# Placement of the next block's row transposes within an expert period on TensorE, ScalarE and VectorE, and the order of bias adds and gathers on the GpSimd queue

A Trainium2 kernel in raw Bass, reviewed for correctness before it was run.

## The reference

~~~python
import jax, jax.numpy as jnp
from jax import lax
import numpy as np
D_MODEL = 1024
BATCH = 1
SEQ = 512
DEPTH = 1
DEC_BATCH = 8
DEC_SEQ = 4
PAST_LEN = 1024
PAGE_SIZE = 128
HEAD_DIM = 64
N_Q_HEADS = 8
N_KV_HEADS = 2
Q_PER_KV = N_Q_HEADS // N_KV_HEADS
WINDOW = 128
ATTN_BLOCK = 128
ATTN_WIDTH = N_Q_HEADS * HEAD_DIM
KV_WIDTH = N_KV_HEADS * HEAD_DIM
CONV_WIDTH = D_MODEL // 4
CONV_K = 3
N_MEM = 256
N_MEM_HEADS = 4
MEM_WIDTH = N_MEM_HEADS * HEAD_DIM
MIX_WIDTH = ATTN_WIDTH + CONV_WIDTH + MEM_WIDTH
IN_WIDTH = ATTN_WIDTH + 2 * KV_WIDTH + 3 * CONV_WIDTH + MEM_WIDTH
N_EXPERTS = 32
TOP_K = 4
D_FF = D_MODEL
SWIGLU_LIMIT = 7.0
SWIGLU_ALPHA = 1.702
MOE_BLOCK = 128
EPS = 1e-5
ATTN_SCALE = HEAD_DIM ** -0.5
kernel_name = "hybrid_swa_shortconv_memxattn_moe_step"
def _rms_f32(x):
    xf = x.astype(jnp.float32)
    return xf * lax.rsqrt(jnp.mean(xf * xf, axis=-1, keepdims=True) + EPS)
def rmsnorm(x, g):
    return (_rms_f32(x) * g.astype(jnp.float32)).astype(x.dtype)
def group_norm_concat(parts, g):
    y = jnp.concatenate([_rms_f32(p) for p in parts], axis=-1) * g.astype(jnp.float32)
    return y.astype(parts[0].dtype)
def alibi_slopes(n):
    return 2.0 ** (-8.0 * jnp.arange(1, n + 1, dtype=jnp.float32) / n)
def sink_attend(s, sinks, v, eq):
    sink_b = sinks[:, :, None, None]
    m = jnp.maximum(jnp.max(s, axis=-1, keepdims=True), sink_b)
    p = jnp.exp(s - m)
    denom = jnp.sum(p, axis=-1, keepdims=True) + jnp.exp(sink_b - m)
    return jnp.einsum(eq, (p / denom).astype(v.dtype), v)
def swa_prompt(q, k, v, sinks, slopes):
    B, S = q.shape[0], q.shape[1]
    L = ATTN_BLOCK
    nb = S // L
    qb = q.reshape(B, nb, L, N_KV_HEADS, Q_PER_KV, HEAD_DIM)
    kb = k.reshape(B, nb, L, N_KV_HEADS, HEAD_DIM)
    vb = v.reshape(B, nb, L, N_KV_HEADS, HEAD_DIM)
    pad = ((0, 0), (1, 0), (0, 0), (0, 0), (0, 0))
    kk = jnp.concatenate([jnp.pad(kb, pad)[:, :-1], kb], axis=2)
    vv = jnp.concatenate([jnp.pad(vb, pad)[:, :-1], vb], axis=2)
    dist = (L + jnp.arange(L))[:, None] - jnp.arange(2 * L)[None, :]
    key_pos = jnp.arange(nb)[:, None] * L - L + jnp.arange(2 * L)[None, :]
    mask = ((dist >= 0) & (dist < WINDOW))[None] & (key_pos >= 0)[:, None, :]
    s = jnp.einsum('bnqkgd,bnskd->bnkgqs', qb, kk).astype(jnp.float32) * ATTN_SCALE
    s = s - slopes[:, :, None, None] * dist.astype(jnp.float32)
    s = jnp.where(mask[None, :, None, None], s, -jnp.inf)
    out = sink_attend(s, sinks, vv, 'bnkgqs,bnskd->bnqkgd')
    return out.reshape(B, S, ATTN_WIDTH)
def swa_decode(q, k_all, v_all, sinks, slopes):
    B, T = q.shape[0], q.shape[1]
    W = k_all.shape[1] - T
    dist = (W + jnp.arange(T))[:, None] - jnp.arange(W + T)[None, :]
    mask = (dist >= 0) & (dist < WINDOW)
    s = jnp.einsum('btkgd,bskd->bkgts', q, k_all).astype(jnp.float32) * ATTN_SCALE
    s = s - slopes[:, :, None, None] * dist.astype(jnp.float32)
    s = jnp.where(mask[None, None, None], s, -jnp.inf)
    out = sink_attend(s, sinks, v_all, 'bkgts,bskd->btkgd')
    return out.reshape(B, T, ATTN_WIDTH)
def mem_kv(mem, g_mem_norm, w_mem_kv):
    B, M, _ = mem.shape
    kv = rmsnorm(mem, g_mem_norm) @ w_mem_kv
    mk, mv = jnp.split(kv, 2, axis=-1)
    return (mk.reshape(B, M, N_MEM_HEADS, HEAD_DIM), mv.reshape(B, M, N_MEM_HEADS, HEAD_DIM))
def mem_attend(q, mk, mv):
    B, T = q.shape[0], q.shape[1]
    s = jnp.einsum('bthd,bmhd->bhtm', q, mk).astype(jnp.float32) * ATTN_SCALE
    w = jax.nn.softmax(s, axis=-1).astype(q.dtype)
    return jnp.einsum('bhtm,bmhd->bthd', w, mv).reshape(B, T, MEM_WIDTH)
def moe(x, w_router, b_router, w_gate_up, b_gate_up, w_down, b_down):
    N, D = x.shape
    logits = (x @ w_router).astype(jnp.float32) + b_router.astype(jnp.float32)
    top_v, top_e = lax.top_k(logits, TOP_K)
    gates = jax.nn.softmax(top_v, axis=-1)
    NK = N * TOP_K
    flat_e = top_e.reshape(NK)
    flat_tok = jnp.arange(NK, dtype=jnp.int32) // TOP_K
    order = jnp.argsort(flat_e)
    sorted_e = flat_e[order]
    counts = jnp.bincount(flat_e, length=N_EXPERTS)
    starts = jnp.cumsum(counts) - counts
    padded = (counts + MOE_BLOCK - 1) // MOE_BLOCK * MOE_BLOCK
    pad_ends = jnp.cumsum(padded)
    pad_starts = pad_ends - padded
    dest_sorted = pad_starts[sorted_e] + jnp.arange(NK, dtype=jnp.int32) - starts[sorted_e]
    n_blocks = -(-NK // MOE_BLOCK) + N_EXPERTS
    rows = n_blocks * MOE_BLOCK
    row_tok = jnp.zeros((rows,), jnp.int32).at[dest_sorted].set(flat_tok[order])
    block_e = jnp.minimum(jnp.searchsorted(pad_ends, jnp.arange(n_blocks) * MOE_BLOCK, side='right'), N_EXPERTS - 1)
    xs = x[row_tok].reshape(n_blocks, MOE_BLOCK, D)
    def expert_block(args):
        xb, e = args
        h = xb @ w_gate_up[e] + b_gate_up[e]
        gate = jnp.minimum(h[:, 0::2], SWIGLU_LIMIT)
        up = jnp.clip(h[:, 1::2], -SWIGLU_LIMIT, SWIGLU_LIMIT)
        glu = gate * jax.nn.sigmoid(gate * SWIGLU_ALPHA)
        return ((up + 1.0) * glu) @ w_down[e] + b_down[e]
    outs = lax.map(expert_block, (xs, block_e)).reshape(rows, D)
    dest = jnp.zeros((NK,), jnp.int32).at[order].set(dest_sorted)
    picked = outs[dest].reshape(N, TOP_K, D)
    return jnp.sum(picked * gates[..., None].astype(x.dtype), axis=1)
def layer(x, mk, mv, win_k, win_v, conv_prev, g_attn_norm, w_in, conv_w, attn_sinks, g_mix_out, w_out,
          g_ffn_norm, w_router, b_router, w_gate_up, b_gate_up, w_down, b_down):
    B, T, _ = x.shape
    xn = rmsnorm(x, g_attn_norm)
    z = xn @ w_in
    c0 = ATTN_WIDTH
    c1 = c0 + KV_WIDTH
    c2 = c1 + KV_WIDTH
    c3 = c2 + CONV_WIDTH
    c4 = c3 + CONV_WIDTH
    c5 = c4 + CONV_WIDTH
    q, k, v, cb, cc, cv, mq = jnp.split(z, [c0, c1, c2, c3, c4, c5], axis=-1)
    q = q.reshape(B, T, N_KV_HEADS, Q_PER_KV, HEAD_DIM)
    k = k.reshape(B, T, N_KV_HEADS, HEAD_DIM)
    v = v.reshape(B, T, N_KV_HEADS, HEAD_DIM)
    slopes = alibi_slopes(N_Q_HEADS).reshape(N_KV_HEADS, Q_PER_KV)
    sinks = attn_sinks.astype(jnp.float32).reshape(N_KV_HEADS, Q_PER_KV)
    if win_k is None:
        attn = swa_prompt(q, k, v, sinks, slopes)
        k_all, v_all, keep = k, v, WINDOW
        conv_prev = jnp.zeros((B, CONV_K - 1, CONV_WIDTH), x.dtype)
    else:
        k_all = jnp.concatenate([win_k, k], axis=1)
        v_all = jnp.concatenate([win_v, v], axis=1)
        attn = swa_decode(q, k_all, v_all, sinks, slopes)
        keep = win_k.shape[1]
    new_wk = k_all[:, -keep:]
    new_wv = v_all[:, -keep:]
    u_all = jnp.concatenate([conv_prev, cc * cv], axis=1)
    conv_y = conv_w[0] * u_all[:, 0:T]
    for j in range(1, CONV_K):
        conv_y = conv_y + conv_w[j] * u_all[:, j:j + T]
    conv_out = cb * conv_y
    new_conv = u_all[:, -(CONV_K - 1):]
    cross = mem_attend(mq.reshape(B, T, N_MEM_HEADS, HEAD_DIM), mk, mv)
    mix = group_norm_concat([attn, conv_out, cross], g_mix_out)
    h = x + mix @ w_out
    hn = rmsnorm(h, g_ffn_norm).reshape(B * T, D_MODEL)
    y = h + moe(hn, w_router, b_router, w_gate_up, b_gate_up, w_down, b_down).reshape(B, T, D_MODEL)
    return y, new_wk, new_wv, new_conv
def setup_inputs(seed: int = 0) -> dict:
    key = jax.random.key(seed)
    ks = jax.random.split(key, 24)
    f32 = jnp.float32
    win_len = min(WINDOW, PAST_LEN)
    def nrm(k, shape, scale):
        return jax.random.normal(k, shape, f32) * scale
    return {
        'x_prompt': nrm(ks[0], (BATCH, SEQ, D_MODEL), 1.0),
        'x_sample': nrm(ks[1], (DEC_BATCH, DEC_SEQ, D_MODEL), 1.0),
        'mem_prompt': nrm(ks[2], (BATCH, N_MEM, D_MODEL), 1.0),
        'cache_win_k': nrm(ks[3], (DEPTH, DEC_BATCH, win_len, N_KV_HEADS, HEAD_DIM), 1.0),
        'cache_win_v': nrm(ks[4], (DEPTH, DEC_BATCH, win_len, N_KV_HEADS, HEAD_DIM), 1.0),
        'state_conv': nrm(ks[5], (DEPTH, DEC_BATCH, CONV_K - 1, CONV_WIDTH), 1.0),
        'cache_mem_k': nrm(ks[6], (DEPTH, DEC_BATCH, N_MEM, N_MEM_HEADS, HEAD_DIM), 1.0),
        'cache_mem_v': nrm(ks[7], (DEPTH, DEC_BATCH, N_MEM, N_MEM_HEADS, HEAD_DIM), 1.0),
        'g_attn_norm': 1.0 + nrm(ks[8], (DEPTH, D_MODEL), 0.01),
        'w_in': nrm(ks[9], (DEPTH, D_MODEL, IN_WIDTH), D_MODEL ** -0.5),
        'conv_w': nrm(ks[10], (DEPTH, CONV_K, CONV_WIDTH), CONV_K ** -0.5),
        'attn_sinks': nrm(ks[11], (DEPTH, N_Q_HEADS), 0.5),
        'g_mem_norm': 1.0 + nrm(ks[12], (DEPTH, D_MODEL), 0.01),
        'w_mem_kv': nrm(ks[13], (DEPTH, D_MODEL, 2 * MEM_WIDTH), D_MODEL ** -0.5),
        'g_mix_out': 1.0 + nrm(ks[14], (DEPTH, MIX_WIDTH), 0.01),
        'w_out': nrm(ks[15], (DEPTH, MIX_WIDTH, D_MODEL), MIX_WIDTH ** -0.5),
        'g_ffn_norm': 1.0 + nrm(ks[16], (DEPTH, D_MODEL), 0.01),
        'w_router': nrm(ks[17], (DEPTH, D_MODEL, N_EXPERTS), D_MODEL ** -0.5),
        'b_router': nrm(ks[18], (DEPTH, N_EXPERTS), 0.01),
        'w_gate_up': nrm(ks[19], (DEPTH, N_EXPERTS, D_MODEL, 2 * D_FF), D_MODEL ** -0.5),
        'b_gate_up': nrm(ks[20], (DEPTH, N_EXPERTS, 2 * D_FF), 0.01),
        'w_down': nrm(ks[21], (DEPTH, N_EXPERTS, D_FF, D_MODEL), D_FF ** -0.5),
        'b_down': nrm(ks[22], (DEPTH, N_EXPERTS, D_MODEL), 0.01),
        'g_final': 1.0 + nrm(ks[23], (D_MODEL,), 0.01),
    }
def reference(x_prompt, x_sample, mem_prompt, cache_win_k, cache_win_v, state_conv, cache_mem_k, cache_mem_v,
              g_attn_norm, w_in, conv_w, attn_sinks, g_mem_norm, w_mem_kv, g_mix_out, w_out, g_ffn_norm,
              w_router, b_router, w_gate_up, b_gate_up, w_down, b_down, g_final):
    yp, ys = x_prompt, x_sample
    wkp_l, wvp_l, cp_l, mkp_l, mvp_l, wks_l, wvs_l, cs_l = [], [], [], [], [], [], [], []
    for l in range(DEPTH):
        mk_p, mv_p = mem_kv(mem_prompt, g_mem_norm[l], w_mem_kv[l])
        yp, wkp, wvp, cp = layer(yp, mk_p, mv_p, None, None, None,
                                 g_attn_norm[l], w_in[l], conv_w[l], attn_sinks[l], g_mix_out[l], w_out[l],
                                 g_ffn_norm[l], w_router[l], b_router[l], w_gate_up[l], b_gate_up[l],
                                 w_down[l], b_down[l])
        ys, wks, wvs, cs = layer(ys, cache_mem_k[l], cache_mem_v[l], cache_win_k[l], cache_win_v[l], state_conv[l],
                                 g_attn_norm[l], w_in[l], conv_w[l], attn_sinks[l], g_mix_out[l], w_out[l],
                                 g_ffn_norm[l], w_router[l], b_router[l], w_gate_up[l], b_gate_up[l],
                                 w_down[l], b_down[l])
        wkp_l.append(wkp)
        wvp_l.append(wvp)
        cp_l.append(cp)
        mkp_l.append(mk_p)
        mvp_l.append(mv_p)
        wks_l.append(wks)
        wvs_l.append(wvs)
        cs_l.append(cs)
    y_prompt = rmsnorm(yp, g_final)
    y_sample = rmsnorm(ys, g_final)
    return (y_prompt, y_sample,
            jnp.stack(wkp_l), jnp.stack(wvp_l), jnp.stack(cp_l), jnp.stack(mkp_l), jnp.stack(mvp_l),
            jnp.stack(wks_l), jnp.stack(wvs_l), jnp.stack(cs_l))
_drawn_inputs = setup_inputs
def setup_inputs(seed=0):
    import zlib
    import numpy as np
    out = dict(_drawn_inputs(seed))
    spreads = {}
    factors = {'g_mem_norm': 2.885, 'b_gate_up': 8.0, 'b_down': 8.0, 'g_final': 5.795}
    for name, (base, spread) in spreads.items():
        noise = np.random.default_rng([zlib.crc32(name.encode()), seed]).standard_normal(out[name].shape)
        drawn = base * np.exp(spread * noise) if base else spread * noise
        out[name] = __import__('jax').numpy.asarray(drawn.astype(out[name].dtype))
    for name, factor in factors.items():
        out[name] = (out[name] * factor).astype(out[name].dtype)
    return out
~~~

## The kernel before

This version passed the check below.

Parts that the change does not touch are left out, as marked.

~~~python
from contextlib import ExitStack
import numpy as np
import concourse.bass as bass
from concourse import mybir
F32 = mybir.dt.float32
F32R = mybir.dt.float32r
I32 = mybir.dt.int32
U32 = mybir.dt.uint32
ALU = mybir.AluOpType
ACT = mybir.ActivationFunctionType
AX = mybir.AxisListType
P = 128
D = 1024
KD = D // P
NPR, NB, TS = 512, 8, 4
NSM = NB * TS
NT = NPR + NSM
NTT = 5
HD = 64
WIN = 128
NMEM = 256
NE, TOPK = 32, 4
LIMIT, ALPHA = 7.0, 1.702
EPS = 1e-5
SCALE = HD ** -0.5
ROWS = [P, P, P, P, NSM]
HALF = NT // 2
BIG = -1e30
CAP = 104
EXTRA = 20
FROM_TABLE = 10
TOP_KEY = 32768
UB = 4
NCH = 6
CHW = 4096
HALVES = 2 * NCH
HW = CHW // 2
HBUF = 4
NBUF = NCH + HBUF // 2
assert NE % UB == 0 and EXTRA % UB == 0 and HALVES % HBUF == 0
BLOCKS = -(-NT // CAP)
assert EXTRA >= (NT * TOPK) // CAP
_C = {}
# ... lines 44 to 49 left out
NCONST = _n
# ... lines 51 to 82 left out
def build(nc, x_prompt, x_sample, mem_prompt, cache_win_k, cache_win_v, win_kT, mem_kT, cache_mem_v,
# ... lines 84 to 87 left out
    with ctx:
        const_dram = nc.inline_tensor(constants(), name="shape_constants")
        const_dram = const_dram.ap() if hasattr(const_dram, "ap") else const_dram
        hn_tbl = nc.dram_tensor("hn_tbl", (NT, D), F32, kind="Internal").ap()
        y_tbl = nc.dram_tensor("y_tbl", (NT, D), F32, kind="Internal").ap()
        empty_slots = nc.inline_tensor(np.tile(np.array([NT, 0], np.float32), (CAP * NE, 1)), name="empty_slots")
        empty_slots = empty_slots.ap() if hasattr(empty_slots, "ap") else empty_slots
        slot_tbl = nc.dram_tensor("slot_tbl", (CAP * NE, 2), F32, kind="Internal").ap()
        def sb(name, w, dt=F32):
            return ctx.enter_context(nc.sbuf_tensor(name, [P, w], dt))
        sems = {}
        def sem(name):
            if name not in sems:
                sems[name] = ctx.enter_context(nc.semaphore(name))
            return sems[name]
        with nc.sbuf_tensor("ring", [P, NBUF * CHW], F32) as ring:
            pass
        with ExitStack() as over:
            raw_b = [over.enter_context(nc.sbuf_tensor(f"raw{q}", [P, CHW], F32)) for q in range(NCH)]
        with ExitStack() as over:
            for q in range(2):
                over.enter_context(nc.sbuf_tensor(f"under{q}", [P, CHW], F32))
            over.enter_context(nc.sbuf_tensor("under2", [P, 9280 - 2 * CHW], F32))
            xl_t = over.enter_context(nc.sbuf_tensor("xl", [P, KD * NT], F32R))
            over.enter_context(nc.sbuf_tensor("under3", [P, 2 * D], F32))
            wh_t = over.enter_context(nc.sbuf_tensor("wh", [P, D], F32R))
        low_b = [sb(f"low{q}", CHW, F32R) for q in range(NCH)]
        high_b = [sb(f"high{i}", HW, F32R) for i in range(HBUF)]
        with nc.sbuf_tensor("area", [P, 8192 + 13 * NT], F32) as area:
# ... lines 117 to 137 left out
        def view(t, off, shape):
            n = int(np.prod(shape))
            names = " ".join(f"d{i}" for i in range(len(shape)))
            ap = t[:, off:off + n]
# ... lines 142 to 166 left out
        W_OFF = 18432
# ... lines 168 to 186 left out
        def moe_buf(shape):
            v = view(area, a[0], shape)
            a[0] += int(np.prod(shape))
            return v
        xg = moe_buf([2, D])
# ... lines 192 to 199 left out
        NVC = NE + EXTRA + 2
# ... lines 201 to 216 left out
        R_OFF = NCH * CHW + (HBUF - 1) * HW
# ... lines 218 to 232 left out
        ROW_ORDER = (2, 3, 4, 0, 1)
# ... lines 234 to 243 left out
        SENTINEL = 3.0e38
# ... lines 245 to 254 left out
        G_ATTN, G_MEM, G_MIX, CONVW, STATE, G_FFN = 0, 8, 16, 24, 30, 62
        psum = ctx.enter_context(nc.psum_tensor("psum", [P, 8 * 512], F32))
# ... lines 257 to 269 left out
        def counted(n):
            return n if isinstance(n, int) and n < FROM_TABLE else n - (NE - FROM_TABLE)
        def wait(eng, name, value):
            if not isinstance(value, int) or value > 0:
                eng.wait_ge(sem(name), value)
        def split(ap, n):
# ... lines 276 to 278 left out
        Z_ORDER = [8, 0, 1, 2, 3, 13, 6, 7, 9, 11, 10, 12, 4, 5]
        Z_AT = {t: i for i, t in enumerate(Z_ORDER)}
        NZ = len(Z_ORDER)
        UNITS = [("swa", n, 8, 256 if n else P) for n in range(4)] + [("sswa", 0, 2, 160), ("smem", 0, 2, 256)] + \
                [("mem", n, 4, 256) for n in range(4)]
        NU = len(UNITS)
        MEM_UNIT = 6
        PARTS = ((0, 1, 2, 3), (4, 5), (6, 7))
        PART_ORDER = (0, 2, 1)
        NJ = [3] + [5] * 3 + [3] * 6
        JB = [sum(NJ[:i]) for i in range(NU + 1)]
        HALF_UNITS = [1 if kind in ("sswa", "smem") else 2 for kind, n, nh, w in UNITS]
        HB = [sum(HALF_UNITS[:i]) for i in range(NU + 1)]
        S_BANK = [0, 0, 0, 0, 0, 2, 0, 2, 0, 0]
# ... lines 293 to 295 left out
        RING = [("part", 0, 0), ("part", 0, 1), ("ss", 0, 0)] + [("part", 0, x) for x in range(2, 6)]
# ... lines 297 to 302 left out
        RING_AT = {job: i for i, job in enumerate(RING)}
        RING_BANKS = (2, 3, 6, 7)
# ... lines 305 to 325 left out
        N_OUT_STORES = 4 + 2 + 2 * NB + 2
# ... lines 327 to 332 left out
        SEQ = [(0, t) for t in range(2, 10)] + [(1, 0), (1, 1), (0, 10), (0, 11)]
        SEQ_LAST = [(0, t) for t in range(2, 12)] + [(1, 0), (1, 1)]
# ... lines 335 to 343 left out
        def _(sp):
# ... lines 345 to 482 left out
            sp.dma_start(gfin, g_final.rearrange("(a n) -> a n", a=1).broadcast_to([P, D])).then_inc(sem("ld_gf"), 16)
            sp.wait_ge(sem("scattered"), (NE - 1) * 16)
            load_rows()
            store_rows(0)
            with sp.If(flag > 0):
# ... lines 488 to 512 left out
                sp.dma_start(gfin, g_final.rearrange("(a n) -> a n", a=1).broadcast_to([P, D])).then_inc(sem("ld_gf"), 16)
                sp.wait_ge(sem("scattered"), (NE + EXTRA - 1) * 16)
                load_rows()
                store_rows(1)
            sp.wait_ge(sem("st_last"), 16)
        @block.gpsimd
        def _(pool):
# ... lines 520 to 546 left out
            def bias_rows(n, part):
                pool.wait_ge(sem(("ld_vec_bias0", "ld_mck_bias1")[part]), n * 16 + 32)
                if not isinstance(n, int):
                    seen = cst[0:1, 0:NVC * (3 + part)].rearrange("p (e c) -> p e c", c=3 + part)
                    nc.gpsimd.tensor_copy(arrived[0:1, part:part + 1], seen[:, bass.ds(n, 1), 0])
# ... lines 552 to 590 left out
            def table_rows(first, last):
                pool.wait_ge(sem("ld_gffn"), 32)
                pool.wait_ge(sem("slot_rows"), 1)
                pool.reg_add(bound, none, CAP * NE - 1)
                for i in range(first, last):
                    n = ROWS[i // TOPK]
                    nc.gpsimd.indirect_dma_start(
                        slot_tbl[:, :], bass.IndirectOffsetOnAxis(ap=slot_i[0:n, i:i + 1].bitcast(U32), axis=0),
                        slot_row[0:n, i, :], None, bounds_check=bound, oob_is_err=False).then_inc(sem("table"), 16)
            def table_slots(n, k):
                pool.wait_ge(sem("ld_cst"), 32)
                nc.gpsimd.tensor_copy(idx_i[0:CAP, k % UB:k % UB + 1], slot_sb[0:CAP, bass.ds(n, 1), 0])
                nc.gpsimd.tensor_copy(gcol[0:CAP, k % UB:k % UB + 1], slot_sb[0:CAP, bass.ds(n, 1), 1]).then_inc(sem("rv_ready"), 1)
                pool.wait_ge(sem("rv_ready"), n)
            def gather(n, k, table=False):
                if not table:
                    pool.wait_ge(sem("idx_ready"), counted(n) + 1)
                pool.reg_add(bound, none, NT - 1)
                nc.gpsimd.indirect_dma_start(
                    xg[0:CAP, k % 2, :], None, hn_tbl[:, :],
                    bass.IndirectOffsetOnAxis(ap=idx_i[0:CAP, k % UB:k % UB + 1].bitcast(U32), axis=0),
                    bounds_check=bound, oob_is_err=False).then_inc(sem("gathered"), 16)
            def scatter(n, k):
                pool.wait_ge(sem("yrow_ready"), n * 2)
                if isinstance(n, int) and 0 < n <= 3:
                    for j in ((0, 1) if n == 1 else (n,)):
                        pool.wait_ge(sem(f"bias_added{j}"), 16)
                wait(pool, "scattered", n * 16 - 16)
                pool.reg_add(bound, none, NT - 1)
                nc.gpsimd.indirect_dma_start(
                    y_tbl[:, :], bass.IndirectOffsetOnAxis(ap=idx_i[0:CAP, (k - 1) % UB:(k - 1) % UB + 1].bitcast(U32), axis=0),
                    yrow[0:CAP, (k - 1) % 2, :], None,
                    bounds_check=bound, oob_is_err=False, compute_op=ALU.add).then_inc(sem("scattered"), 16)
            def head(m):
                if m:
                    slots(m, 0)
                    gather(m, 0)
                    for part in range(2):
                        bias_rows(m, part)
                slots(m + 1, 1)
                wait(pool, "w_used", (m - 1) * HALVES + 9)
                gather(m + 1, 1)
                if not m:
                    bias_rows(1, 0)
            def period(n, k, last=False, table=False, bare=False, overflow=False):
                old = not (last or table or bare)
                if old:
                    slots(n + 2, k)
                if not isinstance(n, int) or n > 0:
                    scatter(n, k)
                if not last:
                    if overflow:
                        bias_rows(n + 1, 0)
                    bias_rows(n + 1, 1)
                    pool.wait_ge(sem("w_used"), n * HALVES + 9)
                if table:
                    table_slots(n + 2, k + 2)
                if old or table:
                    gather(n + 2, k + 2, table)
                if old and not overflow or table:
                    bias_rows(n + 2, 0)
                if isinstance(n, int) and 0 < n < UB:
                    pool.wait_ge(sem("scattered"), n * 16)
                    add_bias(n + 1)
                if old and isinstance(n, int) and 2 <= n < 7:
                    table_rows(4 * (n - 2), 4 * (n - 1))
            gather(0, 0)
            pool.wait_ge(sem("gates_ready"), 3)
            head(0)
            pool.wait_ge(sem("route_ready"), 1)
            flag = pool.value_load(flag_i[0:1, 0:1], min_val=0, max_val=1)
            for par, n in ((0, 3), (1, 2)):
                pool.wait_ge(sem(f"st_h{par}"), 16 * n)
            def add_bias(j):
                pool.wait_ge(sem("bias_row"), 2 * j + 2)
                pool.reg_add(bound, none, NT - 1)
                nc.gpsimd.indirect_dma_start(
                    y_tbl[:, :], bass.IndirectOffsetOnAxis(ap=row_i[0:ROWS[j], j:j + 1].bitcast(U32), axis=0),
                    bias_row(j)[0:ROWS[j], :], None,
                    bounds_check=bound, oob_is_err=False, compute_op=ALU.add).then_inc(sem(f"bias_added{j}"), 16)
            pool.wait_ge(sem("row_ready"), 1)
            add_bias(0)
            add_bias(1)
            for u in range(2 * UB):
                if u == UB:
                    pool.wait_ge(sem("bias_added4"), 16)
                period(u, u)
            with pool.Fori(2, NE // UB - 1) as it:
                for u in range(UB):
                    period(it * UB + u, u, table=True)
            last_slots = bass.IndirectOffsetOnAxis(ap=idx_i[0:CAP, UB - 1:UB].bitcast(U32), axis=0)
            def rows_last(blocks, times):
                pool.wait_ge(sem("ld_gf"), 16 * times)
                pool.wait_ge(sem("scattered"), (blocks - 1) * 16)
                pool.reg_add(bound, none, NT - 1)
                nc.gpsimd.indirect_dma_start(yl[0:CAP, :], None, y_tbl[:, :], last_slots,
                                             bounds_check=bound, oob_is_err=False).then_inc(sem("ld_yl"), 16)
                for s, j in enumerate(ROW_ORDER):
                    pool.wait_ge(sem("ssf_ready"), NTT * (times - 1) + s + 1)
                    nc.gpsimd.tensor_tensor(rsf[0:ROWS[j], j:j + 1], ssf[0:ROWS[j], j:j + 1], mh[0:ROWS[j], 0:1],
                                            ALU.pow).then_inc(sem("rsf_ready"), 1)
            def last_store(times):
                pool.reg_add(bound, none, NT - 1)
                pool.wait_ge(sem("ssl_ready"), 1)
                nc.gpsimd.tensor_tensor(rsl[0:CAP, 0:1], ssl[0:CAP, 0:1], mh[0:CAP, 0:1], ALU.pow).then_inc(sem("rsl_ready"), 1)
                pool.wait_ge(sem("st_y"), 16 * NTT * times)
                pool.wait_ge(sem("yl_ready"), 1)
                nc.gpsimd.indirect_dma_start(y_out[:, :], last_slots, yl[0:CAP, :], None,
                                             bounds_check=bound, oob_is_err=False).then_inc(sem("st_last"), 16)
            for u in range(UB):
                period(NE - UB + u, u, u == UB - 1, u < 2, u == 2)
            rows_last(NE, 1)
            with pool.If(flag == 0):
                last_store(1)
            with pool.Else():
                head(NE)
                with pool.Fori(0, EXTRA // UB) as it:
                    for u in range(UB):
                        period(it * UB + (NE + u), u, overflow=True)
# ... lines 710 to 712 left out
        def _(ac):
# ... lines 714 to 940 left out
            def y_rows(n, k, used):
                ac.wait_ge(sem("w_used"), used)
                if isinstance(n, int) and n == 2:
                    ac.wait_ge(sem("bias_added1"), 16)
                wait(ac, "scattered", n * 16 - 32)
                wait(ac, "rv_ready", n - 1)
                for half in range(2):
# ... lines 948 to 954 left out
                ac.wait_ge(sem("over_ready"), n * 2 + (fh + 1))
                nc.scalar.activation(sg[0:CAP, fh, :], gt[0:CAP, fh, :], ACT.Sigmoid, bias=alimit[0:CAP], scale=-ALPHA).then_inc(sem("sig_ready"), 1)
            def act_high(n, fh):
                ac.wait_ge(sem("act_pe"), n * 2 + (fh + 1))
                nc.scalar.copy(aH[:, 4 * fh:4 * fh + 4, :], split(banks[6 + fh][:, 0:4 * CAP], 4)).then_inc(sem("act_high"), 1)
            def x_high(n):
                for half in range(2):
                    ac.wait_ge(sem("xg_pe"), n * 2 + (half + 1))
                    nc.scalar.copy(xH[:, 4 * half:4 * half + 4, :], split(x_bank(half)[:, 0:4 * CAP], 4)).then_inc(sem("x_high"), 1)
            def bias_seed(n, q):
                ac.wait_ge(sem("bias_cast"), n * 4 + (q + 1))
                if not isinstance(n, int) or n > 0:
                    ac.wait_ge(sem("up_ready" if q % 2 else "glu_made"), n * 2 + (q // 2 - 1))
                nc.scalar.copy(banks[q][0:CAP, :], brow[0:CAP, q * 512:(q + 1) * 512]).then_inc(sem("spare_bias_in"), 1)
            def head(m):
                if m:
                    for i in (10, 11, 12):
                        high_part(m - 1, i, True)
                else:
                    ac.wait_ge(sem("pos_pe"), NTT + 2)
                bias_seed(m, 0)
                x_high(m)
                if not m:
                    ac.wait_ge(sem("gate3_pe"), 1)
                    nc.scalar.copy(gate3T[:, 0:4, :], split(banks[4][:, :], 4))
                    nc.scalar.copy(gate3T[:, 4, 0:NSM], banks[5][:, 0:NSM]).then_inc(sem("gate3T_ready"), 1)
                high_part(m - 1, 13, True)
                bias_seed(m, 1)
                high_part(m - 1, 14, True)
                bias_seed(m, 2)
                bias_seed(m, 3)
            def row_squares(j, times):
                n = ROWS[j]
                ac.wait_ge(sem(f"ld_y{j}"), 16 * times)
                wait(ac, "ssf_raw", 7 * (times - 1) + ROW_ORDER.index(j))
                nc.scalar.activation(jf[0:n], yf[0:n, j, :], ACT.Square, accum_out=ssf[0:n, j:j + 1]).then_inc(sem("ssf_raw"), 1)
            def row_root(j, times):
                ac.wait_ge(sem("yf_ready"), NTT * (times - 1) + j + 1)
                ac.wait_ge(sem("rsf_ready"), NTT * (times - 1) + ROW_ORDER.index(j) + 1)
                nc.scalar.activation(yg[j], yg[j], ACT.Copy, scale=rsf[:, j:j + 1]).then_inc(sem("ssf_raw"), 1)
            def last_squares():
                for half in range(2):
                    ac.wait_ge(sem("yl_sum"), half + 1)
                    if half:
                        ac.wait_ge(sem("ssl_raw"), 1)
                    nc.scalar.activation(jf[0:CAP, 0:512], yl[0:CAP, half * 512:(half + 1) * 512], ACT.Square, scale=1.0 / 32,
                                         accum_out=ssl[0:CAP, half:half + 1]).then_inc(sem("ssl_raw"), 1)
            def period(n, k, last=False):
                for i in range(10 if last else HALVES):
                    if i == 0 and (not isinstance(n, int) or n > 0):
                        y_rows(n, k, n * HALVES + 2)
                    if i == 2:
                        gate_over(n, 0)
                        gate_sigmoid(n, 0)
                    if i == 6:
                        late = isinstance(n, int) and n == 1
                        gate_over(n, 1)
                        if not last and not late:
                            x_high(n + 1)
                        gate_sigmoid(n, 1)
                        if late:
                            x_high(n + 1)
                    if not last or i + 3 < 10:
                        high_part(n, i + 3, last)
                    if isinstance(n, int) and n < UB and (i == 1 or i == 0 == n):
                        bias_evict(n + i)
                    if last and i == 5:
                        row_squares(2, 1)
                    if last and i == 6:
                        row_squares(3, 1)
                        row_squares(4, 1)
                    if last and i == 7:
                        act_high(n, 1)
                        row_squares(0, 1)
                        row_squares(1, 1)
                    if i == 4:
                        act_high(n, 0)
                    if i == 6 and not last:
                        bias_seed(n + 1, 0)
                    if i == 8 and not last:
                        act_high(n, 1)
                    if i >= 9 and not last:
                        bias_seed(n + 1, i - 8)
            ac.wait_ge(sem("lg_pe"), NTT)
            ac.wait_ge(sem("sq_pe"), NTT)
            for par, n in ((0, 3), (1, 2)):
                ac.wait_ge(sem(f"st_h{par}"), 16 * n)
                ac.wait_ge(sem(f"st_hn{par}"), 16 * n)
            for i in (10, 11, 12):
                high_part(-1, i, True)
            ac.wait_ge(sem("gates_ready"), 3)
            ac.wait_ge(sem("zeroed"), 1)
            for c, part in enumerate((2, 3, 2)):
                last = nc.scalar.copy(gate3[:, :, c * NE:(c + 1) * NE], rv_all[:, 0:NE, :, part].rearrange("p e j -> p j e"))
            last.then_inc(sem("gate3_ready"), 1)
            def bias_evict(j):
                n = ROWS[j]
                if j >= 2:
                    ac.wait_ge(sem(f"bias_added{0 if j == 2 else j - 1}"), 16)
                for half in range(2):
                    ac.wait_ge(sem("bias_pe"), 2 * j + half + 1)
                    nc.scalar.copy(bias_row(j)[0:n, half * 512:(half + 1) * 512],
                                   bias_bank(j, half)[0:n, :]).then_inc(sem("bias_row"), 1)
            ac.wait_ge(sem("route_ready"), 1)
            flag = ac.value_load(flag_i[0:1, 0:1], min_val=0, max_val=1)
            head(0)
            for u in range(2 * UB):
                period(u, u)
            with ac.Fori(2, NE // UB - 1) as it:
                for u in range(UB):
                    period(it * UB + u, u)
# ... lines 1066 to 1087 left out
        def _(dv):
# ... lines 1089 to 1433 left out
            def slot_info(n, k, again=True):
                dv.wait_ge(sem("info_pe"), counted(n) + 1)
                wait(dv, "scattered", n * 16 - 48)
                info = banks[6][0:CAP, 416:420]
                if again:
# ... lines 1439 to 1536 left out
            def head(m):
                if m:
                    for i in (10, 11):
                        low_part(m - 1, i, True)
                if not m:
                    slot_info(0, 0, again=False)
                    low_part(m - 1, 10, True)
                else:
                    hot_slots(m, 0)
                    slot_info(m, 0)
                hot_slots(m + 1, 1)
                x_low(m)
                if not m:
                    low_part(m - 1, 11, True)
                low_part(m - 1, 12, True)
                low_part(m - 1, 13, True)
                slot_info(m + 1, 1)
            def row_means(j, times):
                n = ROWS[j]
                dv.wait_ge(sem("ssf_raw"), 7 * (times - 1) + ROW_ORDER.index(j) + 1)
                v.tensor_scalar(ssf[0:n, j:j + 1], ssf[0:n, j:j + 1], 1.0 / D, EPS, ALU.mult, ALU.add).then_inc(sem("ssf_ready"), 1)
            def row_scale(j, times):
                n = ROWS[j]
                dv.wait_ge(sem("rsf_ready"), NTT * (times - 1) + ROW_ORDER.index(j) + 1)
                v.scalar_tensor_tensor(out=yf[0:n, j, :], in0=yf[0:n, j, :], scalar=rsf[0:n, j:j + 1], in1=gfin[0:n],
                                       op0=ALU.mult, op1=ALU.mult).then_inc(sem("yf_ready"), 1)
            def row_weights(j, times):
                dv.wait_ge(sem("ld_gf"), 16 * times)
                dv.wait_ge(sem(f"ld_y{j}"), 16 * times)
                v.tensor_tensor(yg[j], yf[:, j, :], gfin, ALU.mult).then_inc(sem("yf_ready"), 1)
            def rows_final(times):
                row_scale(2, times)
                row_means(0, times)
                row_scale(3, times)
                row_means(1, times)
                row_scale(4, times)
            def last_rows(times):
                dv.wait_ge(sem("ld_yl"), 16 * times)
                dv.wait_ge(sem("w_used"), NE * HALVES + (times - 1) * (EXTRA * HALVES + 2))
                if times == 1:
                    dv.wait_ge(sem("rv_ready"), NE - 1)
                for half in range(2):
                    cols = slice(half * 512, (half + 1) * 512)
                    v.scalar_tensor_tensor(out=yl[0:CAP, cols], in0=banks[4 + half][0:CAP, :], scalar=gcol[0:CAP, UB - 1:UB], in1=yl[0:CAP, cols],
                                           op0=ALU.mult, op1=ALU.add).then_inc(sem("yl_sum"), 1)
                dv.wait_ge(sem("ssl_raw"), 2)
                v.scalar_tensor_tensor(out=ssl[0:CAP, 0:1], in0=ssl[0:CAP, 0:1], scalar=EPS, in1=ssl[0:CAP, 1:2],
                                       op0=ALU.add, op1=ALU.add).then_inc(sem("ssl_ready"), 1)
                dv.wait_ge(sem("rsl_ready"), 1)
                v.scalar_tensor_tensor(out=yl[0:CAP, :], in0=yl[0:CAP, :], scalar=rsl[0:CAP, 0:1], in1=gfin[0:CAP],
                                       op0=ALU.mult, op1=ALU.mult).then_inc(sem("yl_ready"), 1)
            def period(n, k, last=False, table=False, bare=False):
                old = not (last or table or bare)
                for i in range(10 if last else HALVES):
                    if i == 2:
                        clip_up(n, 0)
                    if i == 6:
                        late = isinstance(n, int) and n == 1
                        clip_up(n, 1)
                        if not last and not late:
                            x_low(n + 1)
                    if i == (7 if last else 9):
                        act_low(n, 1)
                    if last and i == 7:
                        row_means(3, 1)
                        row_means(4, 1)
                    if i == 10 and old:
                        slot_info(n + 2, k + 2)
                    if not last or i + 2 < 10:
                        low_part(n, i + 2, last)
                    if i == 0 and old:
                        hot_slots(n + 2, k)
                    if isinstance(n, int) and n == 0 and i == 4:
                        table_keys()
                    if isinstance(n, int) and n == 0 and i == 8:
                        table_tops()
                    if isinstance(n, int) and n == 1 and i in (1, 4, 7, 10):
                        table_gates(i // 3)
                    if i == 2:
                        swiglu(n, 0)
                    if i == 4:
                        act_low(n, 0)
                    if i == 6:
                        swiglu(n, 1)
                        if late:
                            x_low(n + 1)
                    if last and i == 6:
                        row_means(2, 1)
                        row_weights(0, 1)
                        row_weights(1, 1)
            head(0)
            for u in range(2 * UB):
                period(u, u)
            with dv.Fori(2, NE // UB - 1) as it:
                for u in range(UB):
                    period(it * UB + u, u, table=True)
            for u in range(UB):
                period(NE - UB + u, u, u == UB - 1, u < 2, u == 2)
            rows_final(1)
            with dv.If(flag == 0):
                last_rows(1)
            with dv.Else():
                dv.wait_ge(sem("w_used"), NE * HALVES)
                head(NE)
                with dv.Fori(0, EXTRA // UB) as it:
                    for u in range(UB):
                        period(it * UB + (NE + u), u)
                dv.wait_ge(sem("gathered"), (NE + EXTRA + 2) * 16)
                row_means(2, 2)
                row_weights(0, 2)
                row_weights(1, 2)
                row_means(3, 2)
                row_means(4, 2)
# ... lines 1650 to 1652 left out
        def _(pe):
# ... lines 1654 to 2041 left out
            def x_rows(n, k):
                pe.wait_ge(sem("gathered"), n * 16 + 16)
                if isinstance(n, int) and n in (0, NE):
                    pe.wait_ge(sem("gcol_ready"), counted(n) + 1)
                if not isinstance(n, int) or n > 0:
                    pe.wait_ge(sem("act_low"), n * 2 - (0 if isinstance(n, int) and n == NE else 1))
                for half in range(2):
                    for q in range(4):
# ... lines 2050 to 2052 left out
            def act_rows(n, fh, overflow=False):
# ... lines 2054 to 2056 left out
                elif fh == 0:
                    pe.wait_ge(sem("gcol_ready"), min(n + 2, FROM_TABLE) if isinstance(n, int) else FROM_TABLE)
                for q in range(4):
                    last = tr(banks[6 + fh][:, q * CAP:(q + 1) * CAP], up[0:CAP, fh, q * P:(q + 1) * P], ident[0:CAP, 0:CAP])
# ... lines 2061 to 2074 left out
                    kk = (t % 2) * 4 + c
                    ins = products(bank, xH[:, kk, :], xL[:, kk, :], wh[:, c, :], wl[:, c, :], kk == KD - 1)
                ins.then_inc(sem("w_used"), 1)
            def down(n, i, last, middle=None):
                t = half_at(i, last)[1]
                f0 = (t - 8) * 2
                if f0 % 4 == 0:
                    pe.wait_ge(sem("act_low"), n * 2 + (f0 // 4 + 1))
                pe.wait_ge(sem("w_low"), place(n, i) + 1)
                wh, wl = split(high_w(i), 2), split(low_w(t), 2)
                for c in range(2):
                    for dh in range(2):
                        cols = slice(dh * 512, (dh + 1) * 512)
                        ins = products(banks[4 + dh][0:CAP, :], aH[:, f0 + c, :], aL[:, f0 + c, :], wh[:, c, cols], wl[:, c, cols],
                                       f0 + c == KD - 1, f0 + c == 0)
                    if c == 0 and middle:
                        act_rows(n, 1)
                ins.then_inc(sem("w_used"), 1)
            def gate_rows():
                pe.wait_ge(sem("gate3_ready"), 1)
                for j in range(4):
                    tr(banks[4][:, j * P:(j + 1) * P], gate3[:, j, :], ident)
                tr(banks[5][:, 0:NSM], gate3[0:NSM, 4, :], ident[0:NSM, 0:NSM]).then_inc(sem("gate3_pe"), 1)
            def bias_term(j):
                n = ROWS[j]
                pe.wait_ge(sem("gate3T_ready"), 1)
                for half in range(2):
                    mm(bias_bank(j, half)[0:n, :], gate3T[:, j, 0:n], bias_r[:, half * 512:(half + 1) * 512],
                       start=True, stop=True).then_inc(sem("bias_pe"), 1)
            def head(m):
                if m:
                    info(m, 0)
                x_rows(m, 0)
                if not m:
                    gate_rows()
                pe.wait_ge(sem("x_low"), m * 2 + 2)
                gate_up(m - 1, 10, True, 0)
                gate_up(m - 1, 11, True, 0)
                info(m + 1, 1)
            def period(n, k, last=False, table=False, bare=False, overflow=False):
                early = n if isinstance(n, int) and n < UB else None
                if early == 0:
                    bias_term(0)
                if early is not None:
                    pe.wait_ge(sem("gcol_ready"), early + 2)
                    bias_term(early + 1)
                gate_up(n, 0, last, k)
                gate_up(n, 1, last, k)
                gate_up(n, 2, last, k)
                gate_up(n, 3, last, k)
                if early is not None:
                    pe.wait_ge(sem("bias_row"), 2 * early + 4)
                gate_up(n, 4, last, k)
                act_rows(n, 0, overflow)
                gate_up(n, 5, last, k)
                late = isinstance(n, int) and n == 1
                if not last and not late:
                    x_rows(n + 1, k + 1)
                wait(pe, "yrow_ready", n * 2)
                down(n, 6, last)
                if late:
                    x_rows(n + 1, k + 1)
                down(n, 7, last, middle=last)
                if not last:
                    pe.wait_ge(sem("x_low"), n * 2 + 4)
                    gate_up(n, 8, last, k + 1)
                    act_rows(n, 1)
                    gate_up(n, 9, last, k + 1)
                    if not (table or bare):
                        info(n + 2, k)
                down(n, 8 if last else 10, last)
                down(n, 9 if last else 11, last)
            pe.wait_ge(sem("pad_rows"), 1)
            pe.wait_ge(sem("hot_ready"), 1)
            for j in range(NTT):
                last = mm(banks[6][0:CAP, 416:418], hot[:, 0, j, :], rv_all[:, 0, j, 0:2], start=(j == 0), stop=(j == NTT - 1))
            last.then_inc(sem("pos_pe"), 1)
            spare(5, banks[1], ident)
            pe.wait_ge(sem("gates_ready"), 3)
            pe.wait_ge(sem("idx_ready"), 1)
            for j in range(NTT):
                last = mm(banks[6][0:CAP, 416:420], hot[:, 0, j, :], rv_all[:, 0, j, :], start=(j == 0), stop=(j == NTT - 1))
            last.then_inc(sem("info_pe"), 1)
            spare(8, banks[1], ident)
            pe.wait_ge(sem("route_ready"), 1)
            flag = pe.value_load(flag_i[0:1, 0:1], min_val=0, max_val=1)
            for q in range(4):
                last = mm(banks[q][0:CAP, :], bias_r[:, 0:CAP], bias_r[:, 0:512], start=True, stop=True)
            last.then_inc(sem("pos_pe"), 1)
            head(0)
            for u in range(2 * UB):
                period(u, u)
            with pe.Fori(2, NE // UB - 1) as it:
                for u in range(UB):
                    period(it * UB + u, u, table=True)
            for u in range(UB):
                period(NE - UB + u, u, u == UB - 1, u < 2, u == 2)
            with pe.If(flag > 0):
                head(NE)
                with pe.Fori(0, EXTRA // UB) as it:
                    for u in range(UB):
                        period(it * UB + (NE + u), u, overflow=True)
W_START = {0: 0, 1: 128, 2: 256, 3: 384, 8: 512, 13: 640, 4: 768, 5: 896, 9: 1024, 10: 1152, 11: 1280, 12: 1408, 6: 1536, 7: 1664}
W_COLS = np.concatenate([W_START[t] + np.arange(P) for t in (8, 0, 1, 2, 3, 13, 6, 7, 9, 11, 10, 12, 4, 5)])
def laid_out(x):
    cols = lambda a: a.reshape(-1, P).T
    heads = lambda a: a.reshape(2, 4, HD, -1).transpose(1, 0, 2, 3).reshape(512, -1)
    w_in, w_out, g_mix = x["w_in"][0], x["w_out"][0], x["g_mix_out"][0]
    return {
        "x_prompt": x["x_prompt"], "x_sample": x["x_sample"], "mem_prompt": x["mem_prompt"],
        "cache_win_k": x["cache_win_k"], "cache_win_v": x["cache_win_v"],
# ... lines 2186 to 2201 left out
_OUTS = [(NT, D), (1, 1, WIN, 2, HD), (1, 1, WIN, 2, HD), (1, 1, 2, 256), (1, 1, NMEM, 4, HD),
         (1, 1, NMEM, 4, HD), (1, NB, WIN, 2, HD), (1, NB, WIN, 2, HD), (1, NB, 2, 256)]
def kernel(**inputs):
# ... lines 2205 to 2208 left out
    for name, a in laid_out({k: np.asarray(v) for k, v in inputs.items()}).items():
        a = np.ascontiguousarray(a)
        arrays[f"in_{name}"] = a
        args.append(nc.dram_tensor(f"in_{name}", a.shape, mybir.dt.from_np(a.dtype), kind="ExternalInput").ap())
    for i, shape in enumerate(_OUTS):
        args.append(nc.dram_tensor(f"out_{i}", shape, F32, kind="ExternalOutput").ap())
# ... lines 2215 to 2219 left out
~~~

## The change

Each expert period prepares the next block's activations: TensorE transposes the gathered rows (`x_rows`), then ScalarE and VectorE split them into high and low parts (`x_high`, `x_low`). The change does this work after the first down-projection half and after the current block's sigmoid and SwiGLU, in every period but the first. Previously only period 1 did so. A late gather then no longer holds up TensorE or the activation chain. With that slack, GpSimd issues the early `add_bias` transfers ahead of the next gather.

~~~diff
--- before.py
+++ after.py
@@ -642,17 +642,17 @@
                     if overflow:
                         bias_rows(n + 1, 0)
                     bias_rows(n + 1, 1)
                     pool.wait_ge(sem("w_used"), n * HALVES + 9)
+                if isinstance(n, int) and 0 < n < UB:
+                    pool.wait_ge(sem("scattered"), n * 16)
+                    add_bias(n + 1)
                 if table:
                     table_slots(n + 2, k + 2)
                 if old or table:
                     gather(n + 2, k + 2, table)
                 if old and not overflow or table:
                     bias_rows(n + 2, 0)
-                if isinstance(n, int) and 0 < n < UB:
-                    pool.wait_ge(sem("scattered"), n * 16)
-                    add_bias(n + 1)
                 if old and isinstance(n, int) and 2 <= n < 7:
                     table_rows(4 * (n - 2), 4 * (n - 1))
             gather(0, 0)
             pool.wait_ge(sem("gates_ready"), 3)
@@ -1006,9 +1006,9 @@
                     if i == 2:
                         gate_over(n, 0)
                         gate_sigmoid(n, 0)
                     if i == 6:
-                        late = isinstance(n, int) and n == 1
+                        late = not isinstance(n, int) or n > 0
                         gate_over(n, 1)
                         if not last and not late:
                             x_high(n + 1)
                         gate_sigmoid(n, 1)
@@ -1590,9 +1590,9 @@
                 for i in range(10 if last else HALVES):
                     if i == 2:
                         clip_up(n, 0)
                     if i == 6:
-                        late = isinstance(n, int) and n == 1
+                        late = not isinstance(n, int) or n > 0
                         clip_up(n, 1)
                         if not last and not late:
                             x_low(n + 1)
                     if i == (7 if last else 9):
@@ -2126,9 +2126,9 @@
                     pe.wait_ge(sem("bias_row"), 2 * early + 4)
                 gate_up(n, 4, last, k)
                 act_rows(n, 0, overflow)
                 gate_up(n, 5, last, k)
-                late = isinstance(n, int) and n == 1
+                late = not isinstance(n, int) or n > 0
                 if not last and not late:
                     x_rows(n + 1, k + 1)
                 wait(pe, "yrow_ready", n * 2)
                 down(n, 6, last)
~~~

## The check

The check is the build for the chip, then a run in the instruction-level simulator with its race detector on. The run must end, and the outputs must be finite and agree with the reference within bounds. The ways it can end:

A. it passes
B. a data race: two accesses to the same memory (SBUF, PSUM or DRAM) that nothing orders, a PSUM bank conflict among them
C. a semaphore race: a wait that different increments can meet, or an increment or clear that is not ordered with a wait and can change what the wait sees
D. deadlock or hang: instructions wait on each other for ever, whether the build finds the cycle, the simulator stops, or the run times out
E. NaN or inf turns up in an output or on the way
F. wrong values: finite, but they differ from the reference by more than the check allows
G. a read of memory that was never written or still holds another tile's data, or an access out of bounds
H. the build refuses the kernel: no space, an operand or instruction that the hardware rules do not allow, or a check of the builder such as low-precision accumulation
I. the chip stops the program with an error

## The review, before the run

**GpSimd reorder.** In periods 1 to 3, `add_bias(n + 1)` now precedes `gather(n + 2)`.
- It waits for `scattered` at `n * 16`. `scatter` in period n issues the n-th scatter, so the count is reachable.
- It waits for `bias_row` at `2 * (n + 1) + 2`. ScalarE supplies this with `bias_evict(n + 1)` at i == 1 of the same period, which needs an earlier `bias_added` and the `bias_pe` that TensorE's `bias_term(n + 1)` gives at the start of the same period.
- GpSimd has already waited for `w_used` at `n * HALVES + 9`. TensorE passes its own `bias_row` wait, `2 * early + 4`, before that point.
- No cycle forms. Accumulates into `y_tbl` are still separated by the `scattered` and `bias_added` waits.

**xg reuse.** `head(0)` contributes two `w_used` increments, so `n * 12 + 9` means that `down(n, 6)` is done.
- `x_rows(n + 1)` now runs after that point, so the wait no longer covers it.
- `gather(n + 2)` writes `xg[:, n % 2]`, while `x_rows(n + 1)` reads the other slot. The last reader of the written slot, `x_rows(n)`, ran in period n-1. This is safe.

**PSUM and xH/xL in ordinary periods.**
- `x_rows(n + 1)` waits for `act_low` at 2n+1, the same value that `down(n, 6)` needs at f0 == 0.
- `x_high` and `x_low` wait for `xg_pe`, which now follows `gate_up(n, 5)` and `down(n, 6)`. The old xH/xL therefore have no remaining reader.
- `gate_up(n, 8)` keeps its `x_low` wait at `n * 2 + 4`.
- All three engines move together, and period 1 already ran this order and passed.
- In the register loop n is not an int, so all three engines choose late there too.

**Last period: least trust.** The early branch is guarded by `if not last and not late`. The late branch is only `if late:` on all three engines. With n == 1 the missing `last` test did not matter. Now `late = not isinstance(n, int) or n > 0` is also true for `period(31, 3, last=True)`, so each engine emits work for block 32.

1. TensorE emits `x_rows(32, 4)` after `down(31, 6)`. Its first wait is `pe.wait_ge(sem("gathered"), n * 16 + 16)`, which is 528.
2. GpSimd gathers blocks 0 and 1 before and in `head(0)`, then n+2 for n = 0 to 29. Period 30 is `bare` and period 31 is `last`, so neither gathers. That makes 32 gathers and a final count of 512.
3. The next wait could not pass on this path either. For n == NE, `gcol_ready` is wanted at counted(32) + 1 = 11, and a 33rd block's slots are prepared only by the overflow `head(NE)`.
4. ScalarE reaches `x_high(32)` at i == 6 and waits for `xg_pe` at 65. Thirty-two `x_rows` calls of two halves give 64.
5. VectorE reaches `x_low(32)` at i == 6, before `row_means(2, 1)`, so it stops for the same missing transposes.

**Can overflow release it?** The 33rd gather is in GpSimd's `Else` branch, after `rows_last(NE, 1)`.
- `rows_last` waits for `ssf_ready` at 1 to 5, which come from VectorE's `row_means`.
- The first of these, `row_means(2, 1)`, sits behind `x_low(32)`.
- With `flag` set, the wait becomes a closed cycle: TensorE needs GpSimd, GpSimd needs VectorE, and VectorE needs TensorE. With `flag` clear, the gather is never issued.
- Both cases hang.

**What comes first.** Nothing in periods 0 to 30 gives a new unordered access. TensorE stops before writing any bank for block 32, so there is no bank conflict or stale read ahead of the stall. No shape, dtype or allocation changed, and numerics are unchanged up to that point.

Chances: A 2%, B 2%, C 1%, D 93%, E 0.3%, F 0.5%, G 0.5%, H 0.5%, I 0.2%.

Forecast: D

## The result

The version failed with a semaphore race.

~~~text
SemaphoreRace: Pool (I-1591) increments semaphore 143:gathered from 160 to 176 and is not ordered after PE (I-13077)'s wait for it >= 160, which can be met by Pool (I-1528) (incremented it to 160) and also by this update: on hardware the wait may pass after either.
~~~

## The repair

A later version passed the same check. Against the failing version:

~~~diff
--- before.py
+++ after.py
@@ -636,19 +636,19 @@
                 old = not (last or table or bare)
                 if old:
                     slots(n + 2, k)
                 if not isinstance(n, int) or n > 0:
                     scatter(n, k)
                 if not last:
                     if overflow:
                         bias_rows(n + 1, 0)
                     bias_rows(n + 1, 1)
-                    pool.wait_ge(sem("w_used"), n * HALVES + 9)
+                    pool.wait_ge(sem("w_used"), n * HALVES + 10)
                 if isinstance(n, int) and 0 < n < UB:
                     pool.wait_ge(sem("scattered"), n * 16)
                     add_bias(n + 1)
                 if table:
                     table_slots(n + 2, k + 2)
                 if old or table:
                     gather(n + 2, k + 2, table)
                 if old and not overflow or table:
                     bias_rows(n + 2, 0)
@@ -1001,19 +1001,19 @@
                                          accum_out=ssl[0:CAP, half:half + 1]).then_inc(sem("ssl_raw"), 1)
             def period(n, k, last=False):
                 for i in range(10 if last else HALVES):
                     if i == 0 and (not isinstance(n, int) or n > 0):
                         y_rows(n, k, n * HALVES + 2)
                     if i == 2:
                         gate_over(n, 0)
                         gate_sigmoid(n, 0)
                     if i == 6:
-                        late = not isinstance(n, int) or n > 0
+                        late = not last and (not isinstance(n, int) or n > 0)
                         gate_over(n, 1)
                         if not last and not late:
                             x_high(n + 1)
                         gate_sigmoid(n, 1)
                         if late:
                             x_high(n + 1)
                     if not last or i + 3 < 10:
                         high_part(n, i + 3, last)
                     if isinstance(n, int) and n < UB and (i == 1 or i == 0 == n):
@@ -1585,19 +1585,19 @@
                 dv.wait_ge(sem("rsl_ready"), 1)
                 v.scalar_tensor_tensor(out=yl[0:CAP, :], in0=yl[0:CAP, :], scalar=rsl[0:CAP, 0:1], in1=gfin[0:CAP],
                                        op0=ALU.mult, op1=ALU.mult).then_inc(sem("yl_ready"), 1)
             def period(n, k, last=False, table=False, bare=False):
                 old = not (last or table or bare)
                 for i in range(10 if last else HALVES):
                     if i == 2:
                         clip_up(n, 0)
                     if i == 6:
-                        late = not isinstance(n, int) or n > 0
+                        late = not last and (not isinstance(n, int) or n > 0)
                         clip_up(n, 1)
                         if not last and not late:
                             x_low(n + 1)
                     if i == (7 if last else 9):
                         act_low(n, 1)
                     if last and i == 7:
                         row_means(3, 1)
                         row_means(4, 1)
                     if i == 10 and old:
@@ -2121,19 +2121,19 @@
                 gate_up(n, 0, last, k)
                 gate_up(n, 1, last, k)
                 gate_up(n, 2, last, k)
                 gate_up(n, 3, last, k)
                 if early is not None:
                     pe.wait_ge(sem("bias_row"), 2 * early + 4)
                 gate_up(n, 4, last, k)
                 act_rows(n, 0, overflow)
                 gate_up(n, 5, last, k)
-                late = not isinstance(n, int) or n > 0
+                late = not last and (not isinstance(n, int) or n > 0)
                 if not last and not late:
                     x_rows(n + 1, k + 1)
                 wait(pe, "yrow_ready", n * 2)
                 down(n, 6, last)
                 if late:
                     x_rows(n + 1, k + 1)
                 down(n, 7, last, middle=last)
                 if not last:
                     pe.wait_ge(sem("x_low"), n * 2 + 4)
~~~

## Which parts matter

Each of these was run through the same check:

- only the part of the repair at lines 645 to 645 (from `pool.wait_ge(sem("w_used"), n * HALVES + 9)`) of the failing version: deadlocked ("DeadlockException: Deadlock detected! / simulate(): machine quiescent with 15 timeline(s) still parked — deadlock: /   core 0 I-11722: parked on SemWait { wait: SyncWait { sync_type: semaphore, id: 143, ant_name: Some("gathered"), wait_mode: sem_ge_imm, wait_value: Some(528), wait_reg: None }, receive_overhead_ns: 12 }")
- the repair without its part at lines 1010 to 1010 (from `late = not isinstance(n, int) or n > 0`) of the failing version: deadlocked ("DeadlockException: Deadlock detected! / simulate(): machine quiescent with 20 timeline(s) still parked — deadlock: /   core 0 I-11735: parked on SemWait { wait: SyncWait { sync_type: semaphore, id: 255, ant_name: Some("act_low"), wait_mode: sem_ge_imm, wait_value: Some(64), wait_reg: None }, receive_overhead_ns: 12 }")
- the repair without its part at lines 1594 to 1594 (from `late = not isinstance(n, int) or n > 0`) of the failing version: deadlocked ("DeadlockException: Deadlock detected! / simulate(): machine quiescent with 13 timeline(s) still parked — deadlock: /   core 0 I-11735: parked on SemWait { wait: SyncWait { sync_type: semaphore, id: 255, ant_name: Some("act_low"), wait_mode: sem_ge_imm, wait_value: Some(64), wait_reg: None }, receive_overhead_ns: 12 }")
- the repair without its part at lines 2130 to 2130 (from `late = not isinstance(n, int) or n > 0`) of the failing version: deadlocked ("DeadlockException: Deadlock detected! / simulate(): machine quiescent with 19 timeline(s) still parked — deadlock: /   core 0 I-11714: parked on SemWait { wait: SyncWait { sync_type: semaphore, id: 143, ant_name: Some("gathered"), wait_mode: sem_ge_imm, wait_value: Some(528), wait_reg: None }, receive_overhead_ns: 12 }")
- only the part of the repair at lines 1010 to 1010 (from `late = not isinstance(n, int) or n > 0`) of the failing version: failed with a semaphore race, as before
- only the part of the repair at lines 1594 to 1594 (from `late = not isinstance(n, int) or n > 0`) of the failing version: failed with a semaphore race, as before

## Why

The failure reported first comes from making `x_rows(n + 1)` late in the table periods while GpSimd's wait on `w_used` stayed at `n * HALVES + 9`.

**Counting `w_used`.** PE's `head(0)` gives 2 increments through `gate_up(m - 1, 10, True, 0)` and `gate_up(m - 1, 11, True, 0)`. Each ordinary period gives 12. In period n the count is:
- 12n + 8 after `gate_up(n, 5, last, k)`,
- 12n + 9 after `down(n, 6, last)`,
- 12n + 10 after `down(n, 7, last, middle=last)`.

Before the change, except in period 1, `x_rows(n + 1)` stood between 12n + 8 and 12n + 9. Reaching 12n + 9 therefore proved that PE had passed its wait on `gathered`. After the change, from period 1 on, it stands between 12n + 9 and 12n + 10, and the old value proves nothing about that wait.

**Counting `gathered`.** `gather(0, 0)` and `head(0)` give 32, and period n adds `gather(n + 2)`. Period 7 gathers block 9 and brings the count to 160. Period 8, the first period of the register loop, gathers block 10 and takes it from 160 to 176. PE's wait for 160 is in `x_rows(9)`, also in period 8. GpSimd may issue block 10's gather once `w_used` is 105, before PE has passed that wait. Either update can then satisfy it, which is what the message says.

**Why not earlier.** Periods 0 to 7 are `old`, and their gathers also wait on `idx_ready`. VectorE's `slot_info(n + 2, k + 2)` waits on `info_pe`, and PE's `info(n + 2, k)` comes after `x_rows(n + 1)`. The `idx_ready` and `info_pe` increments are in lines left out, so this link is read from names and call order. `table_slots` has no such link, because `gather` skips the wait when `table` is set.

**The repair.** Changing the wait to `n * HALVES + 10` removes the race. It is a real ordering, since the increment to 12n + 10 comes from `down(n, 7, …)`, which follows `x_rows(n + 1)` in PE's program. With this part alone the run went past the race and deadlocked with an instruction parked on `gathered` at 528.

That deadlock is a second, separate fault. `late` lacked a `last` test, so PE runs `x_rows(32)` in period 31 after `down(31, 6)`. It waits for 528, while block 0 to 31's gathers end at 512. The only later gathers of blocks are in GpSimd's `Else` branch, behind `rows_last`. The three `not last and (…)` edits remove this. Omitting any one of them deadlocked. Without PE's edit the run parked on 528; without ScalarE's or VectorE's, on `act_low` at 64. Alone, ScalarE's or VectorE's edit left the race as it was.

Not run: the full repair without the `w_used` edit, and PE's `late` edit alone. The moved `add_bias` is unchanged in the passing version and has nothing to do with either fault.

## On a chip

It could do harm on a chip. The Trainium skill's page "DMA: Bandwidth & Descriptors" says a DMA's 16 increments arrive separately, so with two DMAs in flight on one semaphore, increments from block 10's gather could complete the count of 160 before block 9's rows had all landed, and PE would transpose stale rows of `xg`. How often the two gathers would overlap is not shown; the missing `last` test would hang the program in any case, as the code and the deadlock runs show.

## The review in hindsight

The review found a real fault, and the run with only the `w_used` edit parked on the very wait it named, `gathered` at 528. That fault sits in period 31, while the race is in period 8, so the forecast letter was wrong.

The review noted correctly that "`x_rows(n + 1)` now runs after that point, so the wait no longer covers it." This was the cause of the race. The step that failed came next: the review checked only the data in `xg`, found the two slots disjoint, and wrote "This is safe." It did not ask what the wait did for `gathered`, which both gathers increment. Writing out PE's wait for 160 beside the next gather's step from 160 to 176 would have shown that nothing ordered them.

The second weak step was to carry over to the other periods the true remark "period 1 already ran this order and passed." Period 1 is an `old` period, where `gather` also waits on `idx_ready`. The line `if not table:` in `gather` shows that the table periods drop that wait. The claim "Nothing in periods 0 to 30 gives a new unordered access" rested on these two steps.

## What to carry to other kernels

When a wait is moved past an increment that another engine uses as a progress mark, recount that mark and ask which waits, as well as which buffers, it was protecting. A semaphore that successive DMAs share, and that is waited on at each DMA's count, needs the next DMA ordered after the previous DMA's count, for instance by the issuing engine's own wait or behind another engine's wait for it, even when the two write different slots. Before extending an order that passed in one trip, check whether other kinds of trip drop a wait that kept it safe, and whether the new condition also takes in the last trip. After finding one fault, look for another that occurs earlier in the run.
